# Transformer block with forget-gate attention, top-k sparse attention, gating and feed-forward

A Trainium2 kernel in Tile, and a series of changes to it. Each change is traced through the code, then its result is given.

Float32 operands are split into `F32R` high and low parts, and `mm3` forms each product from three matmuls that accumulate in one PSUM bank. An indexer loop builds the score tiles `SM`, from which 256 keys per row are kept, by bisection for row blocks 5 to 7 and by repeated maxima for blocks 2 to 4. The attention phase steps through 64 units of `weigh` and `average`, interleaved on the tensor engine with the projections and gates of `filler`, and parks its outputs in the DRAM tiles `odr` and `gdr`. The branch products, the first layer norm and a feed-forward in seven-product block form follow; the second feed-forward matrix runs as seven passes over operands from `abd` and `wfo`, and `closing` combines them and stores the rows. Tile derives the waits from the accesses to each tile, slots are shared by tag, and `tc.manual_schedule` sets the tensor engine's order in the attention phase and from the first layer norm onward.

## The inputs

The reference program's inputs, by name, type and shape:

~~~text
x: float32 [1, 1024, 1024]
w_in: float32 [1, 1024, 5712]
b_forget: float32 [1, 8]
w_branch_a: float32 [1, 512, 1024]
w_branch_b: float32 [1, 512, 1024]
w_out: float32 [1, 1024, 1024]
ln1_g: float32 [1, 1024]
ln1_b: float32 [1, 1024]
w_ffn_in: float32 [1, 1024, 5632]
w_ffn_out: float32 [1, 2816, 1024]
ln2_g: float32 [1, 1024]
ln2_b: float32 [1, 1024]
~~~

## The kernel

This version passes the check below.

~~~python
from contextlib import ExitStack
from itertools import chain
import concourse.bass as bass
import concourse.tile as tile
from concourse import mybir
from concourse._compat import with_exitstack
F32 = mybir.dt.float32
F32R = mybir.dt.float32r
BF = mybir.dt.bfloat16
I32 = mybir.dt.int32
AF = mybir.ActivationFunctionType
OP = mybir.AluOpType
AX = mybir.AxisListType
PS = bass.MemoryType.PSUM
DR = bass.MemoryType.DRAM
L = 1024
D = 1024
KT = 8
H = 8
NB = 8
FC = 22
ALPHA = 2.0 ** 0.25
LN_EPS = 1e-5
NEG = -1e30
SENT = -3e38
BIG = 2.0 ** 100
TOPK = 256
IDXT = 7
LAG = 2
W = (1, 1, 1, 1)
PW = 512
BIS = ((7, 6, 5),)
IDX_SCALE = (8 ** -0.5) * (64 ** -0.5)
NMM, NT = 2, 2
AHEAD, LASTC, HURRY = 3, 8, 100
NG = (1, 1, 2, 2, 2, 2, 2, 4)
ORDER = (3, 0, 2, 1)
PHB, PLB = 3, 3
A1 = (1, 2, 2, 2)
VD, LEAD, KSEL = 4, 5, 31
C_FQ, C_FK, C_FV, C_DQ, C_DK, C_DV, C_IQ, C_GA, C_GB, C_MISC = 0, 4, 8, 12, 16, 20, 24, 28, 36, 44
@with_exitstack
def trunk_kernel(ctx: ExitStack, tc: tile.TileContext, xT, xn, wt, wbr, wout, wfi, wfo,
                 lnp, bf, alq, alk, out):
    nc = tc.nc
    te, dve, act, pool, sp = nc.tensor, nc.vector, nc.scalar, nc.gpsimd, nc.sync
    def open_pool(name, bufs=1, **kw):
        s = ExitStack()
        p = s.enter_context(tc.tile_pool(name=name, bufs=bufs, reuse_waits="tile", **kw))
        return p, s
    cst, _c = open_pool("cst")
    ctx.enter_context(_c)
    dram, _d = open_pool("dram", space=DR)
    ctx.enter_context(_d)
    wp, _w = open_pool("wp")
    ctx.enter_context(_w)
    xm, _x = open_pool("xm")
    def f(ap):
        return ap.bitcast(F32)
    jp = wp.tile([128, 128], I32, name="jp", tag="wraw", bufs=2)
    pool.iota(jp, pattern=[[1, 128]], base=0, channel_multiplier=-1)
    identf = cst.tile([128, 128], F32, name="identf")
    dve.tensor_scalar(identf, jp, 0.0, None, op0=OP.is_equal)
    identb = cst.tile([128, 128], BF, name="identb")
    dve.tensor_copy(identb, identf)
    cmask = cst.tile([128, 128], BF, name="cmask")
    dve.tensor_scalar(cmask, jp, 0.0, NEG, op0=OP.is_gt, op1=OP.mult)
    sgn = cst.tile([128, 6, 8], F32, name="sgn")
    wab = cst.tile([128, 6, 8], F32, name="wab")
    epsb = cst.tile([128, 1], F32, name="epsb")
    dve.memset(epsb, LN_EPS)
    def load_w(src, hi=None, lo=None):
        raw = wp.tile([128, 1024], F32, name="wraw", tag="wraw", bufs=2)
        sp.dma_start(raw, src)
        if hi is None:
            hi = wp.tile([128, 1024], F32R, name="whi", tag="whi", bufs=2)
            lo = wp.tile([128, 1024], F32R, name="wlo", tag="wlo", bufs=2)
        act.activation(hi, raw, AF.Copy)
        pool.tensor_tensor(lo, raw, f(hi), op=OP.subtract)
        return hi, lo
    def mm3(ps, terms, first=True, last=True):
        n = len(terms)
        for i, (ah, al, bh, bl) in enumerate(terms):
            te.matmul(ps, ah, bh, start=(first and i == 0), stop=False)
            te.matmul(ps, al, bh, start=False, stop=False)
            te.matmul(ps, ah, bl, start=False, stop=(last and i == n - 1))
    XH, XL = [], []
    for h in range(2):
        XH.append(xm.tile([128, KT, 512], F32R, name=f"xh{h}", tag="x", bufs=4))
        XL.append(xm.tile([128, KT, 512], F32R, name=f"xl{h}", tag="x", bufs=4))
    def proj_half(ps, w, half, m=128, c0=0, n=512):
        hi, lo = w
        mm3(ps, [(hi[:, k * 128:k * 128 + m], lo[:, k * 128:k * 128 + m],
                  XH[half][:, k, c0:c0 + n], XL[half][:, k, c0:c0 + n]) for k in range(KT)])
    psA, _psA = open_pool("psA", space=PS)
    def ps_mm():
        return psA.tile([128, 512], F32, name="mm", tag="mm", bufs=NMM)
    def ps_s(nch):
        return psA.tile([128, nch, 512], F32, name="S", tag=f"S{nch}", bufs=1)
    odr = [dram.tile([4, 128, L], F32, name=f"odr{b}") for b in range(2)]
    gdr = [dram.tile([8, 128, L], F32, name=f"gdr{b}") for b in range(2)]
    fbd = dram.tile([H, 8, L], F32, name="fbd")
    ald = dram.tile([H, 2, L], F32, name="ald")
    alkd = dram.tile([2, L], F32, name="alkd")
    ydr = [dram.tile([128, D], F32, name=f"ydr{t}") for t in range(NB)]
    PAIRS = FC // 2
    abd = [[dram.tile([128, 2, 512], F32, name=f"abd{p}_{j}") for j in range(PAIRS)] for p in range(8)]
    mk, _mk = open_pool("mk")
    SM = {i: mk.tile([128, 128 * (i + 1)], F32, name=f"sm{i}") for i in range(2, 8)}
    stk, _stk = open_pool("stk")
    idx, _idx = open_pool("idx")
    def load_raw(src):
        raw = wp.tile([128, 1024], F32, name="wraw", tag="wraw", bufs=2)
        sp.dma_start(raw, src)
        return raw
    def split_w(raw, eng):
        hi = wp.tile([128, 1024], F32R, name="whi", tag="whi", bufs=2)
        lo = wp.tile([128, 1024], F32R, name="wlo", tag="wlo", bufs=2)
        act.activation(hi, raw, AF.Copy)
        eng.tensor_tensor(lo, raw, f(hi), op=OP.subtract)
        return hi, lo
    rawm = load_raw(wt[C_MISC])
    for h in range(2):
        for k in range(KT):
            xr = idx.tile([128, 512], F32, name="xr", tag=("t4", "r")[k % 2], bufs=(4, 3)[k % 2])
            sp.dma_start(xr, xT[k][:, h * 512:h * 512 + 512])
            act.activation(XH[h][:, k, :], xr, AF.Copy)
            dve.tensor_tensor(XL[h][:, k, :], xr, f(XH[h][:, k, :]), op=OP.subtract)
            if h == 0 and k == 0:
                whm, wlm = split_w(rawm, dve)
        if h == 0:
            raw0 = load_raw(wt[C_IQ])
    ik1 = idx.tile([128, L], F32R, name="ik1")
    ik2 = idx.tile([128, L], F32R, name="ik2")
    iwT = idx.tile([8, L], F32, name="iwT", tag="t4", bufs=4)
    bft = cst.tile([128, 1], F32, name="bft")
    sp.dma_start(bft[32:40], bf)
    z = idx.tile([128, L], F32, name="z", tag="t4", bufs=4)
    for h in range(2):
        s = slice(h * 512, h * 512 + 512)
        ps = ps_mm()
        proj_half(ps, (whm, wlm), h)
        act.activation(ik1[64:128, s], ps[64:128], AF.Copy)
        dve.tensor_tensor(ik2[64:128, s], ps[64:128], f(ik1[64:128, s]), op=OP.subtract)
        act.activation(iwT[0:8, s], ps[0:8], AF.Copy, scale=IDX_SCALE)
        dve.tensor_scalar(z[32:40, s], ps[32:40], bft[32:40], None, op0=OP.add)
    sp.dma_start(f(ik1[0:64]), f(ik1[64:128]))
    sp.dma_start(f(ik2[0:64]), f(ik2[64:128]))
    pw = psA.tile([128, 6, 8], F32, name="pw", tag="T", bufs=NT)
    for b in range(6):
        te.transpose(pw[:, b, :], iwT[0:8, (b + 2) * 128:(b + 3) * 128], identf[0:8, 0:8])
    act.activation(wab, pw, AF.Abs)
    act.activation(sgn, pw, AF.Sign)
    R = slice(32, 40)
    def t4(name):
        return idx.tile([128, L], F32, name=name, tag="t4", bufs=4)
    e = t4("e")
    act.activation(e[R], z[R], AF.Abs)
    act.activation(e[R], e[R], AF.Exp, scale=-1.0)
    u = t4("u")
    dve.tensor_scalar(u[R], e[R], 1.0, None, op0=OP.add)
    ln = t4("ln")
    act.activation(ln[R], u[R], AF.Ln)
    dve.scalar_tensor_tensor(e[R], u[R], 1.0, e[R], op0=OP.subtract, op1=OP.subtract)
    act.activation(u[R], ln[R], AF.Exp, scale=-1.0)
    dve.tensor_tensor(e[R], e[R], u[R], op=OP.mult)
    dve.tensor_tensor(ln[R], ln[R], e[R], op=OP.subtract)
    dve.scalar_tensor_tensor(z[R], z[R], 0.0, ln[R], op0=OP.min, op1=OP.subtract)
    one = idx.tile([128, 128], F32, name="one")
    dve.memset(one, 1.0)
    cs = e
    for b in range(NB):
        s = slice(b * 128, b * 128 + 128)
        dve.tensor_tensor_scan(cs[R, s], one[R], z[R, s], 0.0, op0=OP.mult, op1=OP.add)
    tot = cst.tile([128, NB], F32, name="tot")
    off = cst.tile([128, NB], F32, name="off")
    dve.tensor_copy(tot[R], cs[R].rearrange("p (b t) -> p b t", b=NB)[:, :, 127])
    dve.tensor_tensor_scan(off[R], one[R, :NB], tot[R], 0.0, op0=OP.mult, op1=OP.add)
    dve.tensor_tensor(off[R], off[R], tot[R], op=OP.subtract)
    dve.tensor_tensor(cs[R].rearrange("p (b t) -> p b t", b=NB),
                      cs[R].rearrange("p (b t) -> p b t", b=NB),
                      off[R][:, :, None].to_broadcast([8, NB, 128]), op=OP.add)
    rr = [idx.tile([128, L], F32R, name=f"rr{i}", tag="t4", bufs=4) for i in range(2)]
    act.activation(rr[0][R], cs[R], AF.Copy)
    dve.tensor_tensor(rr[1][R], cs[R], f(rr[0][R]), op=OP.subtract)
    sp.dma_start(fbd[:, 0, :], f(rr[0][R]))
    sp.dma_start(fbd[:, 1, :], f(rr[1][R]))
    r2 = [idx.tile([128, L], F32R, name=f"r2{i}", tag="t4", bufs=4) for i in range(2)]
    for i in range(2):
        act.activation(r2[i][R], f(rr[i][R]), AF.Copy, scale=-1.0)
        sp.dma_start(fbd[:, 6 + i, :], f(r2[i][R]))
    on = idx.tile([128, L], F32R, name="on", tag="t4", bufs=4)
    act.activation(on[R], cs[R], AF.Copy, scale=0.0, bias=1.0)
    for r in (2, 3, 4, 5):
        sp.dma_start(fbd[:, r, :], f(on[R]))
    ar = idx.tile([128, L], F32, name="ar", tag="t4", bufs=4)
    sp.dma_start(ar[0:16], alq)
    sp.dma_start(ar[32:34], alk)
    arr = idx.tile([128, L], F32R, name="arr", tag="t4", bufs=4)
    act.activation(arr[0:16], ar[0:16], AF.Copy)
    act.activation(arr[32:34], ar[32:34], AF.Copy)
    sp.dma_start(ald.rearrange("h r t -> (h r) t"), f(arr[0:16]))
    sp.dma_start(alkd, f(arr[32:34]))
    for c in range(4):
        w = split_w(raw0, pool) if c == 0 else load_w(wt[C_IQ + c])
        iq = [idx.tile([128, 768], F32R, name="iq", tag="iq", bufs=4) for _ in range(2)]
        for q, (half, c0, n, d0) in enumerate(((0, 256, 256, 0), (1, 0, 512, 256))):
            ps = ps_mm()
            proj_half(ps[:, :n], w, half, c0=c0, n=n)
            for a in range(2):
                src = ps[a * 64:a * 64 + 64, :n]
                t = iq[a][:, d0:d0 + n]
                act.activation(t[0:64], src, AF.Copy)
                dve.tensor_tensor(t[64:128], src, f(t[0:64]), op=OP.subtract)
        for a in range(2):
            h = 2 * c + a
            for i in range(2, 8):
                n = 128 * (i + 1)
                nch = 1 if n <= 512 else 2
                m = n // nch
                if nch == 1 and i == 2:
                    S = [psA.tile([128, 512], F32, name="S", tag="O", bufs=1)]
                elif i == IDXT:
                    S = [psA.tile([128, 512], F32, name="S", tag="T", bufs=NT) for _ in range(2)]
                else:
                    S = [ps_s(nch)]
                lq = iq[a][:, (i - 2) * 128:(i - 1) * 128]
                r = idx.tile([128, L], F32, name="r", tag="r", bufs=3)
                rv = r[:, :n].rearrange("p (a b) -> p a b", a=nch)
                for x in range(nch):
                    o = S[x][:, :m] if len(S) == nch == 2 else (S[0][:, x, :m] if nch == 2 or i == 3 else S[0][:, :m])
                    te.matmul(o, lq, ik1[:, x * m:x * m + m], start=True, stop=False)
                    te.matmul(o, lq, ik2[:, x * m:x * m + m], start=False, stop=True)
                    if len(S) == nch:
                        act.activation(rv[:, x], o, AF.Relu, scale=wab[:, i - 2, h:h + 1])
                if len(S) < nch:
                    act.activation(rv, S[0][:, :, :m], AF.Relu, scale=wab[:, i - 2, h:h + 1])
                if h == 0:
                    dve.tensor_scalar(SM[i], r[:, :n], sgn[:, i - 2, h:h + 1], None, op0=OP.mult)
                else:
                    dve.scalar_tensor_tensor(SM[i], r[:, :n], sgn[:, i - 2, h:h + 1], SM[i],
                                             op0=OP.mult, op1=OP.add)
    for i in range(2, 8):
        dg = SM[i][:, i * 128:]
        pool.affine_select(dg, dg, pattern=[[-1, 128]], base=0, channel_multiplier=1,
                           compare_op=OP.is_ge, fill=NEG)
    _idx.close()
    def select_by_max(i):
        for _ in range(TOPK // 8):
            m8 = mk.tile([128, 8], F32, name="m8", tag="m8", bufs=2)
            dve.max(m8, SM[i])
            dve.match_replace(SM[i], m8, SM[i], SENT)
        dve.tensor_scalar(SM[i], SM[i], SENT, -BIG, op0=OP.not_equal, op1=OP.mult)
    def select_by_bisection(blocks, tag):
        nb = len(blocks)
        def st(n, dt=I32):
            return mk.tile([128, nb], dt, name=f"{n}{tag}")
        u, mp, nt, a, u1, v1, t = (st(n) for n in ("u", "mp", "nt", "a", "u1", "v1", "t"))
        s, thr, k = (st(n, F32) for n in ("s", "thr", "k"))
        for x, i in enumerate(blocks):
            dve.memset(thr[:, x:x + 1], float(2 * TOPK - 1 - 128 * (i + 1)))
        def count(bias):
            for x, i in enumerate(blocks):
                j = at.tile([128, L], BF, name="junk", tag="junk", bufs=1)
                act.activation(j[:, :128 * (i + 1)], SM[i], AF.Sign, bias=bias(x), accum_out=s[:, x:x + 1])
            dve.tensor_tensor(a, s, thr, op=OP.is_ge)
        count(lambda x: 0.0)
        dve.tensor_scalar(u, a, 31, None, op0=OP.logical_shift_left)
        dve.tensor_scalar(mp, a, 1, None, op0=OP.subtract)
        dve.tensor_scalar(mp, mp, 0x7FFFFFFF, None, op0=OP.bitwise_and)
        for b in range(30, -1, -1):
            dve.scalar_tensor_tensor(nt, u, 1 << b, mp, op0=OP.bitwise_or, op1=OP.bitwise_xor)
            count(lambda x: f(nt)[:, x:x + 1])
            dve.scalar_tensor_tensor(u, a, b, u, op0=OP.logical_shift_left, op1=OP.bitwise_or)
        dve.tensor_scalar(u1, u, 0xFFFF, None, op0=OP.bitwise_and)
        dve.tensor_scalar(u1, u1, 1, None, op0=OP.add)
        dve.tensor_scalar(t, u, 16, None, op0=OP.logical_shift_right)
        dve.tensor_scalar(v1, u1, 16, None, op0=OP.logical_shift_right)
        dve.tensor_tensor(t, t, v1, op=OP.add)
        dve.tensor_scalar(u1, u1, 0xFFFF, None, op0=OP.bitwise_and)
        dve.scalar_tensor_tensor(u1, t, 16, u1, op0=OP.logical_shift_left, op1=OP.bitwise_or)
        dve.tensor_scalar(mp, mp, -0x80000000, None, op0=OP.bitwise_xor)
        dve.tensor_tensor(v1, u1, mp, op=OP.bitwise_xor)
        for x, i in enumerate(blocks):
            j = at.tile([128, L], BF, name="junk", tag="junk", bufs=1)
            dve.tensor_scalar(j[:, :128 * (i + 1)], SM[i], f(v1)[:, x:x + 1], 0.0, op0=OP.is_ge, op1=OP.add,
                              accum_out=s[:, x:x + 1])
        dve.tensor_scalar(a, s, float(TOPK), None, op0=OP.is_ge)
        dve.tensor_scalar(a, a, 31, 31, op0=OP.logical_shift_left, op1=OP.arith_shift_right)
        dve.tensor_tensor(v1, u, u1, op=OP.bitwise_xor)
        dve.tensor_tensor(v1, v1, a, op=OP.bitwise_and)
        dve.tensor_tensor(v1, v1, u, op=OP.bitwise_xor)
        dve.tensor_tensor(v1, v1, mp, op=OP.bitwise_xor)
        dve.tensor_scalar(t, v1, 0x7FFFFFFF, None, op0=OP.bitwise_and)
        dve.tensor_scalar(k, f(t), 2.0 ** -126, None, op0=OP.is_ge)
        dve.tensor_tensor(k, k, f(v1), op=OP.mult)
        for x, i in enumerate(blocks):
            S, ki, ci = SM[i], k[:, x:x + 1], s[:, x:x + 1]
            j = at.tile([128, L], BF, name="junk", tag="junk", bufs=1)
            dve.tensor_scalar(j[:, :128 * (i + 1)], S, ki, 0.0, op0=OP.is_gt, op1=OP.add, accum_out=ci)
            dve.tensor_scalar(ci, ci, -1.0, float(TOPK), op0=OP.mult, op1=OP.add)
            for c in range(0, 128 * (i + 1), 512):
                m = min(512, 128 * (i + 1) - c)
                Sc = S[:, c:c + m]
                e = at.tile([128, 512], BF, name="e", tag="e")[:, :m]
                cum = at.tile([128, 512], F32, name="cum", tag="cum")[:, :m]
                dve.tensor_scalar(e, Sc, ki, None, op0=OP.is_equal)
                dve.tensor_tensor_scan(cum, e, e, 0.0, op0=OP.add, op1=OP.max)
                dve.scalar_tensor_tensor(e, cum, ci, e, op0=OP.is_le, op1=OP.mult)
                if c + m < 128 * (i + 1):
                    dve.tensor_tensor(ci, ci, cum[:, m - 1:m], op=OP.subtract)
                dve.scalar_tensor_tensor(Sc, Sc, ki, e, op0=OP.is_gt, op1=OP.add)
                dve.tensor_scalar(Sc, Sc, BIG, BIG, op0=OP.mult, op1=OP.subtract)
    at, _at = open_pool("at")
    def proj_steps(ps, w, half):
        hi, lo = w
        for k in range(KT):
            mm3(ps, [(hi[:, k * 128:k * 128 + 128], lo[:, k * 128:k * 128 + 128],
                      XH[half][:, k], XL[half][:, k])], k == 0, k == KT - 1)
            yield
    def gate(br, c):
        w = load_w(wt[(C_GA, C_GB)[br] + c])
        for h in range(2):
            ps = ps_mm()
            yield from proj_steps(ps, w, h)
            g = at.tile([128, 512], F32, name="g", tag="g", bufs=2)
            act.activation(g, ps, AF.Tanh, scale=0.5)
            sp.dma_start(gdr[br][c, :, h * 512:h * 512 + 512], g)
    def project(br, pr, made):
        qc, kc, vc = ((C_FQ, C_FK, C_FV), (C_DQ, C_DK, C_DV))[br]
        T = [[stk.tile([128, L], F32R, name=nm, tag=nm, bufs=3) for nm in ("Q1", "K1", "Q2", "K2")]
             for _ in range(2)]
        w = load_w(wt[qc + pr])
        for h in range(2):
            s = slice(h * 512, h * 512 + 512)
            ps = ps_mm()
            yield from proj_steps(ps, w, h)
            for a in range(2):
                Q1 = T[a][0]
                src = ps[a * 64:a * 64 + 64]
                act.activation(Q1[0:64, s], src, AF.Copy, scale=0.125)
                dve.scalar_tensor_tensor(Q1[64:128, s], src, 0.125, f(Q1[0:64, s]),
                                         op0=OP.mult, op1=OP.subtract)
        w = load_w(wt[kc + pr])
        for h in range(2):
            s = slice(h * 512, h * 512 + 512)
            ps = ps_mm()
            yield from proj_steps(ps, w, h)
            for a in range(2):
                K1, K2 = T[a][1], T[a][3]
                src = ps[a * 64:a * 64 + 64]
                act.activation(K1[0:64, s], src, AF.Copy)
                dve.tensor_tensor(K2[0:64, s], src, f(K1[0:64, s]), op=OP.subtract)
        for a in range(2):
            hd = 2 * pr + a
            Q1, K1, Q2, K2 = T[a]
            sp.dma_start(f(Q2[0:64]), f(Q1[0:64]))
            sp.dma_start(f(K1[64:128]), f(K1[0:64]))
            if br == 0:
                sp.dma_start(f(Q2[64:68]), fbd[hd, 0:4])
                sp.dma_start(f(K2[64:68]), fbd[hd, 4:8])
            else:
                sp.dma_start(f(Q2[64:66]), ald[hd])
                sp.dma_start(f(K2[64:66]), alkd)
        V = [at.tile([128, NB, 128], F32R, name="V", tag="V", bufs=3) for _ in range(2)]
        made += [t + [v] for t, v in zip(T, V)]
        w = load_w(wt[vc + pr])
        vT = []
        def turn_v(h):
            tv = ps_mm().rearrange("p (t c) -> p t c", t=4)
            for t in range(4):
                te.transpose(tv[:, t, :], vT[h][:, t * 128:t * 128 + 128], identf)
            for a in range(2):
                src = tv[:, :, a * 64:a * 64 + 64]
                hv = V[a][:, h * 4:h * 4 + 4, 0:64]
                act.activation(hv, src, AF.Copy)
                dve.tensor_tensor(V[a][:, h * 4:h * 4 + 4, 64:128], src, f(hv), op=OP.subtract)
        for h in range(2):
            ps = ps_mm()
            for k, _ in enumerate(proj_steps(ps, w, h)):
                if h and k == VD:
                    turn_v(0)
                yield
            vT.append(at.tile([128, 512], F32, name="vT", tag="g", bufs=2))
            act.activation(vT[h], ps, AF.Copy)
        late.append(lambda: turn_v(1))
    def weigh(br, G, P, Q1, K1, Q2, K2):
        nb = 4 if br == 0 else 2
        if True:
            for i in (2 * G, 2 * G + 1):
                n = 128 * (i + 1)
                nn = max(n, 256)
                nch = 1 if n <= 512 else 2
                m = nn // nch
                S = ps_s(nch)
                qs = slice(i * 128, i * 128 + 128)
                diag = br == 0 or i < 2
                d0 = i * 128 - (nch - 1) * m
                for x in range(nch):
                    ks = slice(x * m, x * m + m)
                    te.matmul(S[:, x, :m], Q1[:, qs], K1[:, ks], start=True, stop=False)
                    if diag and x == nch - 1:
                        te.matmul(S[:, x, d0:d0 + 128], identb, cmask, start=False, stop=False)
                    te.matmul(S[:, x, :m], Q2[:64 + nb, qs], K2[:64 + nb, ks], start=False, stop=True)
                m = n // nch
                Sv = S[:, :nch, :m]
                p = at.tile([128, L], F32, name="p", tag="p", bufs=4)[:, :n]
                pv = p.rearrange("p (a b) -> p a b", a=nch)
                st = at.tile([128, 4], F32, name="st", tag="st", bufs=6)
                if diag:
                    dve.tensor_reduce(st[:, 1:2], Sv, axis=AX.XY, op=OP.max, negate=True)
                    act.activation(pv, Sv, AF.Exp, bias=st[:, 1:2], accum_out=st[:, 2:3])
                else:
                    dve.tensor_tensor_reduce(pv, Sv, SM[i].rearrange("p (a b) -> p a b", a=nch), 1.0, SENT,
                                             op0=OP.add, op1=OP.max, accum_out=st[:, 0:1])
                    dve.tensor_scalar(st[:, 1:2], st[:, 0:1], -1.0, None, op0=OP.mult)
                    act.activation(p, p, AF.Exp, bias=st[:, 1:2], accum_out=st[:, 2:3])
                dve.reciprocal(st[:, 3:4], st[:, 2:3])
                for c in range(0, n, PW):
                    pc = p[:, c:min(n, c + PW)]
                    pool.tensor_scalar(pc, pc, st[:, 3:4], 1.0, op0=OP.mult, op1=OP.mult)
                P.append(p)
                yield
    def average(br, hd, G, P, V):
        if True:
            O = psA.tile([128, 256], F32, name="O", tag="O", bufs=1)
            def turn(y):
                T = psA.tile([128, 512], F32, name="T", tag="T", bufs=NT)
                ph = at.tile([128, 512], F32R, name="ph", tag="ph", bufs=PHB)
                pl = at.tile([128, 512], F32R, name="pl", tag="pl", bufs=PLB)
                last = y == G
                blocks = [(1, 0, 0), (2, 0, 1), (3, 1, 1)] if last else \
                    [(0, 0, 0), (1, 0, 1), (2, 1, 0), (3, 1, 1)]
                if last:
                    blocks = [(2, 0, 0), (3, 0, 1), (1, 1, 1)]
                    c = 128
                    pool.memset(f(ph[:, 0:128]), 0.0)
                    pool.memset(f(pl[:, 0:128]), 0.0)
                else:
                    c = 0
                for s, jj, qq in blocks:
                    j = 2 * y + jj
                    te.transpose(T[:, s * 128:s * 128 + 128], P[qq][:, j * 128:j * 128 + 128], identf)
                act.activation(ph[:, c:], T[:, c:], AF.Copy)
                dve.tensor_tensor(pl[:, c:], T[:, c:], f(ph[:, c:]), op=OP.subtract)
                return last, ph, pl
            def gather(y, last, ph, pl):
                for jj in range(2):
                    j = 2 * y + jj
                    r0 = ((1 - jj) if last else jj) * 256
                    te.matmul(O, V[:, j, :], ph[:, r0:r0 + 256], start=(j == 0), stop=False)
                    te.matmul(O, V[:, j, :], pl[:, r0:r0 + 256], start=False, stop=(last and jj == 1))
            ready = []
            for y in range(G + 1):
                ready.append(turn(y))
                yield
                if len(ready) > LAG:
                    gather(y - LAG, *ready.pop(0))
                    if y < G or ready:
                        yield
            while ready:
                gather(G + 1 - len(ready), *ready.pop(0))
                if ready:
                    yield
            o = at.tile([64, 256], F32, name="o", tag="o", bufs=3)
            act.activation(o, O[64:128], AF.Copy)
            dve.tensor_tensor(o, O[0:64], o, op=OP.add)
            r0 = (hd % 2) * 64
            sp.dma_start(odr[br][hd // 2, r0:r0 + 64, G * 256:G * 256 + 256], o)
            yield
    gates = [gate(br, c) for br in range(2) for c in range(8)]
    units = [[] for _ in range(8)]
    late = []
    def filler():
        count = 0
        for n in range(8):
            for g in [gates.pop(0) for _ in range(NG[n])] + \
                    ([project(*divmod(n + 1, 4), units[n + 1])] if n < 7 else []):
                for _ in g:
                    count += 1
                    if late and count >= VD:
                        late.pop()()
                    yield
                count = 0
        while late:
            late.pop()()
    total = [16 * g + (48 if n < 7 else 0) for n, g in enumerate(NG)]
    done = [0]
    def fill(work, upto):
        while done[0] < upto:
            done[0] += 1
            next(work, None)
    def scores(k, P):
        n, a, G = todo[k]
        return weigh(n // 4, G, P, *units[n][a][:4])
    todo = [(n, a, G) for n in range(8) for a in range(2) for G in ORDER]
    order = tc.manual_schedule(engines={te.engine})
    order.__enter__()
    for _ in project(0, 0, units[0]):
        pass
    work = filler()
    P = []
    for _ in scores(0, P):
        fill(work, done[0] + LEAD)
    lead = done[0]
    for k, (n, a, G) in enumerate(todo):
        Pn = []
        ahead = scores(k + 1, Pn) if k < 63 else iter(())
        back = average(n // 4, 2 * (n % 4) + a, G, P, units[n][a][4])
        nb = 2 * (G + 1)
        slots = [back] * nb
        slots.insert(A1[G], ahead)
        slots.insert(0, ahead)
        if k == KSEL:
            for blocks in BIS:
                select_by_bisection(blocks, blocks[0])
            for i in range(2, 8):
                if not any(i in blocks for blocks in BIS):
                    select_by_max(i)
        at0 = done[0]
        part = sum(W[g] for _, _, g in todo[8 * n:k + 1])
        goal = sum(total[:n]) + total[n] * part // (2 * sum(W)) + lead * (64 - k) // 64
        for x, g in enumerate(slots):
            next(g, None)
            fill(work, at0 + (goal - at0) * (x + 1) // len(slots))
        for g in (ahead, back):
            for _ in g:
                pass
        P = Pn
    for _ in work:
        pass
    order.__exit__(None, None, None)
    _at.close()
    _psA.close()
    psB, _psB = open_pool("psB", space=PS)
    def ps_b():
        return psB.tile([128, 512], F32, name="ob", tag="ob", bufs=4)
    _stk.close()
    _mk.close()
    bp, _bp = open_pool("bp")
    wo, _wo = open_pool("wo", side="right")
    WOH, WOL = [], []
    for k in range(KT):
        WOH.append(wo.tile([128, D], F32R, name=f"woh{k}"))
        WOL.append(wo.tile([128, D], F32R, name=f"wol{k}"))
    def load_raw_b(src, shape):
        raw = bp.tile(shape, F32, name="braw", tag="braw", bufs=2)
        sp.dma_start(raw, src)
        return raw
    def load_o(o, br, s):
        for k in range(0, 4, 2):
            raw = load_raw_b(odr[br][k:k + 2, :, s].rearrange("k p t -> p k t"), [128, 2, 512])
            act.activation(o[:, 0, k:k + 2], raw, AF.Copy)
            dve.tensor_tensor(o[:, 1, k:k + 2], raw, f(o[:, 0, k:k + 2]), op=OP.subtract)
    def load_wb(br, c2):
        raw = load_raw(wbr[br, c2])
        wh, wl = (wp.tile([128, 1024], F32R, name=n, tag=n, bufs=2) for n in ("whi", "wlo"))
        act.activation(wh, raw, AF.Copy)
        pool.tensor_tensor(wl[:, 0:512], raw[:, 0:512], f(wh[:, 0:512]), op=OP.subtract)
        dve.tensor_tensor(wl[:, 512:1024], raw[:, 512:1024], f(wh[:, 512:1024]), op=OP.subtract)
        return wh, wl
    MH, ML, WB = [None] * 2, [None] * 2, [None] * 2
    for h in (1, 0):
        s = slice(h * 512, h * 512 + 512)
        if h:
            O = [xm.tile([128, 2, 4, 512], F32R, name=f"oh{br}", tag="x", bufs=4) for br in range(2)]
        else:
            O = [bp.tile([128, 2, 4, 512], F32R, name=f"ol{br}") for br in range(2)]
        MH[h] = xm.tile([128, KT, 512], F32R, name=f"mh{h}", tag="x", bufs=4)
        ML[h] = xm.tile([128, KT, 512], F32R, name=f"ml{h}", tag="x", bufs=4)
        load_o(O[0], 0, s)
        load_o(O[1], 1, s)
        for c2 in (range(4) if h else range(3, -1, -1)):
            m = []
            for br in range(2):
                if h or c2 < 3:
                    with tc.high_priority(offset=HURRY):
                        WB[br] = load_wb(br, c2)
                wh, wl = WB[br]
                for x in range(2):
                    c = 2 * c2 + x
                    g = bp.tile([128, 512], F32, name="g", tag="g", bufs=7)
                    sp.dma_start(g, gdr[br][c, :, s])
                    ps = ps_b()
                    mm3(ps, [(wh[:, b0:b0 + 128], wl[:, b0:b0 + 128], O[br][:, 0, k], O[br][:, 1, k])
                             for k, b0 in enumerate(range(x * 512, x * 512 + 512, 128))])
                    dve.scalar_tensor_tensor(g, g, 1.0, ps, op0=OP.add, op1=OP.mult)
                    m.append(g)
                    if br:
                        dve.tensor_tensor(g, g, m[x], op=OP.add)
                        act.activation(MH[h][:, c], g, AF.Copy, scale=0.5)
                        dve.scalar_tensor_tensor(ML[h][:, c], g, 0.5, f(MH[h][:, c]),
                                                 op0=OP.mult, op1=OP.subtract)
            k = c2 + 4 * (1 - h)
            raw = load_raw_b(wout[k * 128:k * 128 + 128], [128, 1024])
            act.activation(WOH[k], raw, AF.Copy)
            pool.tensor_tensor(WOL[k], raw, f(WOH[k]), op=OP.subtract)
    _bp.close()
    order = tc.manual_schedule(engines={te.engine})
    order.__enter__()
    fin, _fin = open_pool("fin")
    TOK = [(t + 4) % NB for t in range(NB)]
    Y = [fin.tile([128, D], F32, name=f"y{t}") for t in range(NB)]
    for t in range(NB):
        sp.dma_start(Y[t], xn[TOK[t] * 128:TOK[t] * 128 + 128])
    def ln_vec(pool_, i):
        v = pool_.tile([128, D], F32, name=f"ln{i}")
        sp.dma_start(v, lnp[i:i + 1].to_broadcast([128, D]))
        return v
    def add_half(y, ns, ps, bs, n):
        dve.scalar_tensor_tensor(y[:, ns], y[:, ns], ALPHA, ps, op0=OP.mult, op1=OP.add)
        dve.bn_stats(bs[:, n, :], y[:, ns])
    def layer_norm(pool_, y, bs, g, b, spread=False):
        mv = pool_.tile([128, 6], F32, name="mv", tag="mv", bufs=2)
        dve.bn_aggr(mv[:, 0:2], bs)
        act.activation(mv[:, 2:3], mv[:, 1:2], AF.Sqrt, bias=epsb)
        dve.reciprocal(mv[:, 3:4], mv[:, 2:3])
        dve.tensor_scalar(mv[:, 4:5], mv[:, 1:2], LN_EPS, mv[:, 3:4], op0=OP.add, op1=OP.mult)
        dve.scalar_tensor_tensor(mv[:, 5:6], mv[:, 4:5], -0.5, mv[:, 3:4], op0=OP.mult, op1=OP.mult)
        dve.scalar_tensor_tensor(mv[:, 4:5], mv[:, 5:6], 1.5, mv[:, 3:4], op0=OP.add, op1=OP.mult)
        for n in range(2):
            ns = slice(n * 512, n * 512 + 512)
            dve.scalar_tensor_tensor(y[:, ns], y[:, ns], mv[:, 0:1], g[:, ns], op0=OP.subtract, op1=OP.mult)
            if spread:
                act.activation(y[:, ns], y[:, ns], AF.Copy, scale=mv[:, 4:5])
                pool.tensor_tensor(y[:, ns], y[:, ns], b[:, ns], op=OP.add)
            else:
                dve.scalar_tensor_tensor(y[:, ns], y[:, ns], mv[:, 4:5], b[:, ns], op0=OP.mult, op1=OP.add)
            yield ns
    def turn(src, h, l):
        tp = psB.tile([128, 4, 128], F32, name="tp", tag="tp", bufs=4)
        for k in range(4):
            te.transpose(tp[:, k, :], src[:, k * 128:k * 128 + 128], identf)
        act.activation(h, tp, AF.Copy)
        dve.tensor_tensor(l, tp, f(h), op=OP.subtract)
    x0h = xm.tile([128, KT, 512], F32R, name="x0h", tag="x", bufs=4)
    x0l = xm.tile([128, KT, 512], F32R, name="x0l", tag="x", bufs=4)
    x1h = xm.tile([128, KT, 512], F32R, name="x1h", tag="x", bufs=4)
    x1l = xm.tile([128, KT, 512], F32R, name="x1l", tag="x", bufs=4)
    B11, B21 = ((x0h[:, q * 4:q * 4 + 4], x0l[:, q * 4:q * 4 + 4]) for q in range(2))
    B22, T1 = ((x1h[:, q * 4:q * 4 + 4], x1l[:, q * 4:q * 4 + 4]) for q in range(2))
    def first_half(t):
        s = slice(t * 128, t * 128 + 128)
        for q, (h, l) in enumerate((B11, B21)):
            turn(Y[t][:, q * 512:q * 512 + 512], h[:, :, s], l[:, :, s])
    def sums(t, eng):
        a, b = slice(0, 512), slice(512, 1024)
        y, z = Y[t], Y[t + 4]
        r = fin.tile([128, 512], F32, name="r2", tag="r2", bufs=4)
        eng.tensor_tensor(y[:, a], z[:, a], y[:, a], op=OP.subtract)
        eng.tensor_tensor(r, z[:, b], y[:, a], op=OP.subtract)
        eng.tensor_tensor(z[:, a], z[:, b], z[:, a], op=OP.subtract)
        eng.tensor_tensor(y[:, b], y[:, b], r, op=OP.subtract)
        return [(r, T2), (z[:, a], T3), (y[:, a], T1), (z[:, b], B22), (y[:, b], T4)]
    g1, b1 = ln_vec(fin, 0), ln_vec(fin, 1)
    T2, T3, T4 = [], [], []
    made = []
    for t in range(NB):
        half, c0 = divmod(TOK[t] * 128, 512)
        bs = fin.tile([128, 2, 6], F32, name="bs", tag="bs", bufs=2)
        for n in range(2):
            ns = slice(n * 512, n * 512 + 512)
            ps = ps_b()
            mm3(ps, [(MH[half][:, k, c0:c0 + 128], ML[half][:, k, c0:c0 + 128],
                      WOH[k][:, ns], WOL[k][:, ns]) for k in range(KT)])
            add_half(Y[t], ns, ps, bs, n)
        for _ in layer_norm(fin, Y[t], bs, g1, b1):
            pass
        sp.dma_start(ydr[t], Y[t])
        if t >= 4:
            first_half(t - 4)
            made.append(sums(t - 4, pool if t < 7 else dve))
    _wo.close()
    ffr, _ffr = open_pool("ffr", side="right")
    for T, n in ((T2, "t2"), (T3, "t3"), (T4, "t4")):
        T += [ffr.tile([128, 4, 512], F32R, name=f"{n}{x}") for x in "hl"]
    turns = [(src, [v[:, :, t * 128:t * 128 + 128] for v in T]) for t, m in enumerate(made) for src, T in m]
    def some_turns(n):
        for src, (h, l) in turns[:n]:
            turn(src, h, l)
        del turns[:n]
    ring = [(wp, "whi", 2), (wp, "wlo", 2), (wp, "whi", 2), (wp, "wlo", 2)] + [(ffr, "ws", 2)] * 2
    def slot():
        at_ = ring.pop(0)
        ring.append(at_)
        return at_[0].tile([128, 2, 512], F32R, name="w", tag=at_[1], bufs=at_[2])
    def split(s, raw):
        act.activation(s[:, 0], raw, AF.Copy)
        pool.tensor_tensor(s[:, 1], raw, f(s[:, 0]), op=OP.subtract)
    def product(ps, w, x, first=True, last=True):
        mm3(ps, [(w[:, 0, k * 128:k * 128 + 128], w[:, 1, k * 128:k * 128 + 128], x[0][:, k], x[1][:, k])
                 for k in range(4)], first, last)
    def c11(bank, w, between=None):
        ps = bank()
        product(ps, w[0], B11)
        u = ffr.tile([128, 2, 512], F32, name="u", tag="u", bufs=AHEAD)
        act.activation(u[:, 0], ps, AF.Copy)
        if between:
            between()
        ps = bank()
        product(ps, w[1], B21)
        dve.tensor_tensor(u[:, 1], ps, u[:, 0], op=OP.add)
        act.activation(u[:, 1], u[:, 1], AF.Silu)
        return u
    ahead = []
    some_turns(4)
    for c in range(AHEAD):
        raw = load_raw(wfi[c])
        w = [slot(), slot()]
        split(w[0], raw[:, 0:512])
        split(w[1], raw[:, 512:1024])
        ahead.append(c11(ps_b, w, lambda: some_turns(4)))
        some_turns(4)
    _fin.close()
    _psB.close()
    psC, _psC = open_pool("psC", space=PS)
    def ps_c():
        return psC.tile([128, 512], F32, name="pb", tag="pb", bufs=8)
    ffl, _ffl = open_pool("ffl")
    ring[0:0] = [(ffl, "wt0", 1)]
    ring += [(ffl, f"wt{k}", 1) for k in range(1, 4)]
    for c in range(FC):
        g = load_raw(wfi[c])
        up = ffl.tile([128, 1024], F32, name="wup", tag="wup", bufs=2)
        sp.dma_start(up, wfi[FC + c])
        g1_, g2_, u1_, u2_ = g[:, 0:512], g[:, 512:1024], up[:, 0:512], up[:, 512:1024]
        new = c >= len(ahead)
        a11, a12 = (slot(), slot()) if new else (None, None)
        s2, s3, s1, s4, a22 = (slot() for _ in range(5))
        r1, r2, r3, r4 = (ffl.tile([128, 512], F32, name="ss", tag="ss", bufs=4) for _ in range(4))
        dve.tensor_tensor(r1, u1_, u2_, op=OP.add)
        dve.tensor_tensor(r2, r1, g1_, op=OP.subtract)
        dve.tensor_tensor(r3, g1_, u1_, op=OP.subtract)
        dve.tensor_tensor(r4, g2_, r2, op=OP.subtract)
        if new:
            split(a11, g1_)
            split(a12, g2_)
        split(s2, r2)
        split(s3, r3)
        split(s1, r1)
        split(s4, r4)
        split(a22, u2_)
        u = c11(ps_c, (a11, a12)) if new else ahead[c]
        h = ffl.tile([128, 2, 512], F32, name="h", tag="h", bufs=3)
        U, sg, h0, h1 = u[:, 0], u[:, 1], h[:, 0], h[:, 1]
        def add(to, w, x, *more):
            ps = ps_c()
            product(ps, w, x)
            for o, i in ((to, to), *more) if to is not None else more:
                dve.tensor_tensor(o, ps, i, op=OP.add)
        add(U, s2, T2)
        add(None, s3, T3, (h0, U))
        add(None, s1, T1, (h1, h0), (U, U))
        add(U, s4, B22)
        act.activation(U, U, AF.Silu)
        add(h0, a22, T4)
        dve.tensor_tensor(h1, h1, U, op=OP.mult)
        dve.tensor_tensor(h0, h0, sg, op=OP.mult)
        j, x = divmod(c, 2)
        cols = slice(x * 256, x * 256 + 256)
        wb = ffl.tile([128, 4, 256], F32, name="wb", tag="wb", bufs=1)
        for y in range(2):
            rows = wfo[(2 * j + y) * 128:(2 * j + y + 1) * 128]
            sp.dma_start(wb[:, 2 * y:2 * y + 2], rows.rearrange("p (a n) -> p a n", a=2)[:, :, cols])
        b11, b12, b21, b22 = (wb[:, y] for y in range(4))
        dve.tensor_tensor(b11, b12, b11, op=OP.subtract)
        dve.tensor_tensor(b12, b22, b12, op=OP.subtract)
        dve.tensor_tensor(b22, b22, b11, op=OP.subtract)
        dve.tensor_tensor(b21, b21, b22, op=OP.subtract)
        for p, b in ((5, b11), (7, b12), (6, b22), (4, b21)):
            sp.dma_start(abd[p][j][:, 1, cols], b)
        if x == 0:
            even, even_u = h, U
            continue
        a11, a21, a12, a22 = even[:, 0], even[:, 1], h0, h1
        for p, a in ((1, a11), (2, a12), (4, a22)):
            sp.dma_start(abd[p][j][:, 0], a)
        q2, q3, q4 = U, sg, even_u
        dve.tensor_tensor(q3, a11, a21, op=OP.subtract)
        dve.tensor_tensor(a21, a21, a22, op=OP.add)
        dve.tensor_tensor(q2, a21, a11, op=OP.subtract)
        dve.tensor_tensor(q4, a12, q2, op=OP.subtract)
        for p, a in ((7, q3), (5, a21), (6, q2), (3, q4)):
            sp.dma_start(abd[p][j][:, 0], a)
    _ffl.close()
    _ffr.close()
    _psC.close()
    fe, _fe = open_pool("fe")
    fy, _fy = open_pool("fy", side="right")
    psD, _psD = open_pool("psD", space=PS)
    fring = []
    def prepare(p, j):
        k = len(fring)
        fring.append(None)
        if k % 2 == 0:
            big = xm.tile([128, 2, 4, 512], F32R, name="fs", tag="x", bufs=4) if k // 2 % 6 < 4 else \
                fe.tile([128, 2, 4, 512], F32R, name="fs", tag="fs", bufs=2)
            fring[k] = big
        s = fring[k - k % 2][:, k % 2]
        if 2 <= k < 6:
            raw = f(wp.tile([128, 1024], F32R, name="w", tag=("whi", "wlo")[k % 2], bufs=2))
        elif k < 7 or k % 3 == 0:
            raw = wp.tile([128, 1024], F32, name="wraw", tag="wraw", bufs=2)
        else:
            raw = fe.tile([128, 1024], F32, name="fraw", tag="fraw", bufs=4)
        if p > 3:
            sp.dma_start(raw, abd[p][j].rearrange("p a n -> p (a n)"))
        else:
            r0, c0 = (2 * j + (p > 1)) * 128, (p > 2) * 512
            sp.dma_start(raw[:, 512:1024], wfo[r0:r0 + 128, c0:c0 + 512])
            sp.dma_start(raw[:, 0:512], abd[p][j][:, 0])
        act.activation(s[:, 0:2].rearrange("p a n -> p (a n)"), raw, AF.Copy)
        dve.tensor_tensor(s[:, 2], raw[:, 0:512], f(s[:, 0]), op=OP.subtract)
        pool.tensor_tensor(s[:, 3], raw[:, 512:1024], f(s[:, 1]), op=OP.subtract)
        return s[:, 0], s[:, 2], s[:, 1], s[:, 3]
    def step(acc, t, tiles, j):
        s = slice(t * 128, t * 128 + 128)
        mm3(acc[t], [(ah[:, s], al[:, s], bh, bl) for ah, al, bh, bl in tiles], j == 0, j + len(tiles) == PAIRS)
    us = [fy.tile([128, 512], F32, name=f"us{t}") for t in range(4)]
    bss = [fy.tile([128, 2, 6], F32, name=f"bs{t}") for t in range(NB)]
    yt, V2 = [], []
    ha, hb = slice(0, 512), slice(512, 1024)
    def scaled(o, i):
        dve.scalar_tensor_tensor(o, o, ALPHA, i, op0=OP.mult, op1=OP.add)
    def plus(o, ps, a=None):
        dve.tensor_tensor(o, ps, o if a is None else a, op=OP.add)
    def closing(p, t, ps):
        y, z = (yt + [None] * NB)[t:t + 5:4]
        u, bs, bz = us[t], bss[t], bss[t + 4]
        if p == 1:
            act.activation(u, ps, AF.Copy)
        elif p == 2:
            scaled(y[:, ha], ps)
            plus(y[:, ha], u)
            dve.bn_stats(bs[:, 0, :], y[:, ha])
        elif p == 6:
            plus(u, ps)
            scaled(z[:, ha], u)
        elif p == 5:
            v = fy.tile([128, 512], F32, name="v", tag="v", bufs=2)
            plus(v, ps, u)
            scaled(y[:, hb], v)
            scaled(z[:, hb], v)
        elif p == 3:
            plus(y[:, hb], ps)
            dve.bn_stats(bs[:, 1, :], y[:, hb])
            for ns in layer_norm(fy, y, bs, *V2, True):
                sp.dma_start(out[TOK[t] * 128:TOK[t] * 128 + 128, ns], y[:, ns])
        elif p == 7:
            plus(z[:, hb], ps)
            dve.bn_stats(bz[:, 1, :], z[:, hb])
            plus(z[:, ha], ps)
        else:
            plus(z[:, ha], ps)
            dve.bn_stats(bz[:, 0, :], z[:, ha])
            for ns in layer_norm(fy, z, bz, *V2, t < 2):
                sp.dma_start(out[t * 128:t * 128 + 128, ns], z[:, ns])
    for p in (1, 2, 6, 5, 3, 7, 4):
        acc = [psD.tile([128, 512], F32, name="acc", tag="acc", bufs=8) for _ in range(4)]
        tiles = []
        for j in range(PAIRS):
            if j == 8 and p in (2, 6):
                for t in range(4):
                    yt.append(fy.tile([128, D], F32, name=f"y{len(yt)}"))
                    sp.dma_start(yt[-1], ydr[len(yt) - 1])
            elif j == 4 and p == 5:
                V2.extend((ln_vec(fy, 2), ln_vec(fy, 3)))
            if p == 1 and j < 6:
                with tc.high_priority(offset=HURRY):
                    tiles.append(prepare(p, j))
            else:
                tiles.append(prepare(p, j))
            if p != 4 or j < PAIRS - LASTC:
                for t in range(4):
                    step(acc, t, tiles[j:], j)
        for t in range(4):
            if p == 4:
                step(acc, t, tiles[PAIRS - LASTC:], PAIRS - LASTC)
            closing(p, t, acc[t])
    order.__exit__(None, None, None)
    _psD.close()
    _fe.close()
    _x.close()
    _fy.close()
def _layout(i):
    import numpy as np
    def chunks(w):
        k, n = w.shape
        return w.reshape(k // 128, 128, n // 128, 128).transpose(2, 1, 0, 3)
    x = np.asarray(i["x"])[0]
    w = np.asarray(i["w_in"])[0]
    misc = np.zeros((1024, 128), w.dtype)
    misc[:, 0:8] = w[:, 3656:3664]
    misc[:, 32:40] = w[:, 1536:1544]
    misc[:, 64:128] = w[:, 3592:3656]
    tr = np.concatenate([w[:, 0:1536], w[:, 1544:3080], w[:, 3080:3592], w[:, 3664:5712], misc], axis=1)
    wt = chunks(tr).reshape(-1, 128, 1024)
    wbr = np.stack([chunks(np.asarray(i[n])[0]) for n in ("w_branch_a", "w_branch_b")])
    wbr = wbr.reshape(2, 4, 2, 128, 512).transpose(0, 1, 3, 2, 4).reshape(2, 4, 128, 1024)
    wfi = chunks(np.asarray(i["w_ffn_in"])[0]).reshape(-1, 128, 1024)
    lnp = np.stack([np.asarray(i[n])[0] for n in ("ln1_g", "ln1_b", "ln2_g", "ln2_b")])
    t = np.arange(1024, dtype=np.float32)
    alq = np.zeros((16, 1024), np.float32)
    for h in range(8):
        alq[2 * h] = -(2.0 ** -(h + 1)) * t
        alq[2 * h + 1] = 2.0 ** -(h + 1)
    alk = np.stack([np.ones(1024, np.float32), t])
    return {"xT": x.T, "xn": x, "wt": wt, "wbr": wbr, "wout": np.asarray(i["w_out"])[0],
            "wfi": wfi, "wfo": np.asarray(i["w_ffn_out"])[0], "lnp": lnp,
            "bf": np.asarray(i["b_forget"]).reshape(8, 1), "alq": alq, "alk": alk}
def kernel(**inputs):
    import numpy as _np
    import concourse.bacc as _bacc
    import concourse.tile as _tile
    from concourse import mybir as _mybir
    from concourse.bass_utils import run_bass_kernel_spmd as _run
    nc = _bacc.Bacc("TRN2", target_bir_lowering=False, num_devices=1)
    arrays, args = {}, {}
    for name, a in _layout(inputs).items():
        a = _np.ascontiguousarray(a)
        arrays[f"in_{name}_dram"] = a
        args[name] = nc.dram_tensor(f"in_{name}_dram", a.shape, _mybir.dt.from_np(a.dtype),
                                    kind="ExternalInput").ap()
    args["xT"] = args["xT"].rearrange("(k p) t -> k p t", p=128)
    o = nc.dram_tensor("out_0_dram", (1024, 1024), _mybir.dt.float32, kind="ExternalOutput").ap()
    with _tile.TileContext(nc) as tc:
        trunk_kernel(tc, **args, out=o)
    r = _run(nc, [arrays], core_ids=[0])
    return r.results[0]["out_0_dram"].reshape(1, 1024, 1024)
~~~

## The check

Each version is built for the chip and then run in the instruction-level simulator with its race detector on. The run must end, and the outputs must be finite and agree with the reference within bounds. A version can fail by a data race (a PSUM bank conflict among them), a semaphore race, a deadlock, NaN or inf, wrong values, a read of memory that it has not written, or a refusal by the build. The simulator fills memory that was never written with NaN and refuses most reads of bytes that still belong to an earlier tile. Tile gives a tile its slot at its first write; tiles of one tag take their slots in the order in which the code first writes them, while other ready work may be reordered; a deadlock over slots is found when the kernel is built.

## Change 1, to the kernel above

~~~diff
--- before.py
+++ after.py
@@ -33,7 +33,7 @@
 IDX_SCALE = (8 ** -0.5) * (64 ** -0.5)
 NMM, NT = 2, 2
 AHEAD, LASTC, HURRY = 3, 8, 100
-NG = (1, 1, 2, 2, 2, 2, 2, 4)
+NG = (1, 1, 1, 2, 2, 2, 2, 4)
 ORDER = (3, 0, 2, 1)
 PHB, PLB = 3, 3
 A1 = (1, 2, 2, 2)
@@ -201,6 +201,18 @@
     act.activation(arr[32:34], ar[32:34], AF.Copy)
     sp.dma_start(ald.rearrange("h r t -> (h r) t"), f(arr[0:16]))
     sp.dma_start(alkd, f(arr[32:34]))
+    def proj_steps(ps, w, half):
+        hi, lo = w
+        for k in range(KT):
+            mm3(ps, [(hi[:, k * 128:k * 128 + 128], lo[:, k * 128:k * 128 + 128],
+                  XH[half][:, k], XL[half][:, k])], k == 0, k == KT - 1)
+            yield
+    def half_gate(br, c, w, h, tile):
+        ps = ps_mm()
+        yield from proj_steps(ps, w, h)
+        g = tile()
+        act.activation(g, ps, AF.Tanh, scale=0.5)
+        sp.dma_start(gdr[br][c, :, h * 512:h * 512 + 512], g)
     for c in range(4):
         w = split_w(raw0, pool) if c == 0 else load_w(wt[C_IQ + c])
         iq = [idx.tile([128, 768], F32R, name="iq", tag="iq", bufs=4) for _ in range(2)]
@@ -212,6 +224,10 @@
                 t = iq[a][:, d0:d0 + n]
                 act.activation(t[0:64], src, AF.Copy)
                 dve.tensor_tensor(t[64:128], src, f(t[0:64]), op=OP.subtract)
+        if c == 0:
+            wg = load_w(wt[C_GA])
+        first = half_gate(0, 0, wg, c, lambda: idx.tile([128, L], F32, name="r", tag="r", bufs=3)[:, :512]) \
+            if c < 2 else iter(())
         for a in range(2):
             h = 2 * c + a
             for i in range(2, 8):
@@ -240,6 +256,10 @@
                 else:
                     dve.scalar_tensor_tensor(SM[i], r[:, :n], sgn[:, i - 2, h:h + 1], SM[i],
                                              op0=OP.mult, op1=OP.add)
+                if a or i > 4:
+                    next(first, None)
+        for _ in first:
+            pass
     for i in range(2, 8):
         dg = SM[i][:, i * 128:]
         pool.affine_select(dg, dg, pattern=[[-1, 128]], base=0, channel_multiplier=1,
@@ -312,20 +332,10 @@
                 dve.scalar_tensor_tensor(Sc, Sc, ki, e, op0=OP.is_gt, op1=OP.add)
                 dve.tensor_scalar(Sc, Sc, BIG, BIG, op0=OP.mult, op1=OP.subtract)
     at, _at = open_pool("at")
-    def proj_steps(ps, w, half):
-        hi, lo = w
-        for k in range(KT):
-            mm3(ps, [(hi[:, k * 128:k * 128 + 128], lo[:, k * 128:k * 128 + 128],
-                      XH[half][:, k], XL[half][:, k])], k == 0, k == KT - 1)
-            yield
     def gate(br, c):
         w = load_w(wt[(C_GA, C_GB)[br] + c])
         for h in range(2):
-            ps = ps_mm()
-            yield from proj_steps(ps, w, h)
-            g = at.tile([128, 512], F32, name="g", tag="g", bufs=2)
-            act.activation(g, ps, AF.Tanh, scale=0.5)
-            sp.dma_start(gdr[br][c, :, h * 512:h * 512 + 512], g)
+            yield from half_gate(br, c, w, h, lambda: at.tile([128, 512], F32, name="g", tag="g", bufs=2))
     def project(br, pr, made):
         qc, kc, vc = ((C_FQ, C_FK, C_FV), (C_DQ, C_DK, C_DV))[br]
         T = [[stk.tile([128, L], F32R, name=nm, tag=nm, bufs=3) for nm in ("Q1", "K1", "Q2", "K2")]
@@ -468,7 +478,7 @@
             r0 = (hd % 2) * 64
             sp.dma_start(odr[br][hd // 2, r0:r0 + 64, G * 256:G * 256 + 256], o)
             yield
-    gates = [gate(br, c) for br in range(2) for c in range(8)]
+    gates = [gate(br, c) for br in range(2) for c in range(8)][1:]
     units = [[] for _ in range(8)]
     late = []
     def filler():
@@ -854,18 +864,18 @@
             plus(z[:, ha], ps)
             dve.bn_stats(bz[:, 0, :], z[:, ha])
             for ns in layer_norm(fy, z, bz, *V2, t < 2):
-                sp.dma_start(out[t * 128:t * 128 + 128, ns], z[:, ns])
+                sp.dma_start(out[(t + 4) * 128:(t + 5) * 128, ns], z[:, ns])
     for p in (1, 2, 6, 5, 3, 7, 4):
         acc = [psD.tile([128, 512], F32, name="acc", tag="acc", bufs=8) for _ in range(4)]
         tiles = []
         for j in range(PAIRS):
-            if j == 8 and p in (2, 6):
+            if j == 4 and p in (2, 6):
                 for t in range(4):
                     yt.append(fy.tile([128, D], F32, name=f"y{len(yt)}"))
                     sp.dma_start(yt[-1], ydr[len(yt) - 1])
             elif j == 4 and p == 5:
                 V2.extend((ln_vec(fy, 2), ln_vec(fy, 3)))
-            if p == 1 and j < 6:
+            if p == 1 and j < 5:
                 with tc.high_priority(offset=HURRY):
                     tiles.append(prepare(p, j))
             else:
~~~

The change moves the first gate chunk into the indexer loop, shortens `gates`, lowers one entry of `NG`, loads `yt` earlier, narrows the high-priority loads, and edits the output rows in the last branch of `closing`. Two things are to be checked: whether `wg` keeps its `whi` and `wlo` slots until both calls of `half_gate` have read it, and whether the rows that `closing` stores for `z` are that tile's tokens.

The first writes of tag `whi` come in this order: `whm`, the `w` of `c == 0`, `wg`, the `w` of `c == 1`, the `w` of `c == 2`. With `bufs=2`, `wg` takes a slot freed by an earlier tile, and the `w` of `c == 2` is the first that can need the slot of `wg`; `wlo` runs the same way. `next(first, None)` runs three times for `a == 0` and six times for `a == 1`, which covers eight steps and the store, and `for _ in first:` drains what is left. Both readers of `wg` therefore stand before the write of `c == 2`, and the slot waits for them.

`TOK` is `(t + 4) % NB`, so tiles 0 to 3 hold token blocks 4 to 7 and tiles 4 to 7 hold blocks 0 to 3. In `closing`, `z` is `yt[t + 4]`, which is token block `t`. The new store sends it to `out[(t + 4) * 128:(t + 5) * 128, ns]`, rows 512 to 1023, the rows that the `p == 3` branch already stores from `y`. No other line writes `out`. Rows 0 to 511 are never written and read back as NaN.

Verdict: it produces NaN or inf.

Result: the version produced NaN or inf.

~~~text
output 0 (1, 1024, 1024): relative error nan (under 2e-2 is asked for); farthest at (0, 0, 0): nan for 3.7252049446105957; 524288 of 1048576 elements are not finite
~~~

## Change 2, to the kernel above

~~~diff
--- before.py
+++ after.py
@@ -32,7 +32,7 @@
 BIS = ((7, 6, 5),)
 IDX_SCALE = (8 ** -0.5) * (64 ** -0.5)
 NMM, NT = 2, 2
-AHEAD, LASTC, HURRY = 3, 8, 100
+AHEAD, LASTC, HURRY = 2, 6, 100
 NG = (1, 1, 2, 2, 2, 2, 2, 4)
 ORDER = (3, 0, 2, 1)
 PHB, PLB = 3, 3
~~~

The change lowers `AHEAD` from 3 to 2 and `LASTC` from 8 to 6. Two things are to be checked: whether all entries of `turns` are issued before `fin` closes and `T2`, `T3` and `T4` are read, and whether two `u` buffers and the shifted `ring` order let every tile, `even_u` included, live until its last reader.

`sums` returns five entries for each of four token tiles, so `turns` holds 20. `some_turns(4)` runs once before the loop and twice in each of two trips: 4 + 2 × 8 = 20. All entries are issued before `_fin.close()`. Until then `c11` multiplies its weights only by `B11` and `B21`, which `first_half` filled; `T2`, `T3` and `T4` are first read in the `FC` loop.

The two `u` tiles belong to `c` 0 and 1. The third is made at `c == 2`, after the code of `c == 1` that writes `q4 = even_u` and stores it. For every later `u` likewise, the last readers of the one two trips back stand earlier in code, so two slots suffice. Four `slot()` calls rotate `ring` to begin with both `ws` entries; with `wt0` to `wt3` it has ten entries, each tag listed as often as its `bufs`. A trip takes at most seven, split and multiplied in one order, so reuse waits only for earlier splits and matmuls.

With `LASTC` 6, pass 4 steps `j` 0 to 4 in the loop and 5 to 10 at the end. Those six tiles lie in four pair tiles of six available, and 5 + 6 equals `PAIRS`.

Verdict: it passes the check.

Result: the version passed the check.

## Change 3, to the kernel above

~~~diff
--- before.py
+++ after.py
@@ -32,7 +32,7 @@
 BIS = ((7, 6, 5),)
 IDX_SCALE = (8 ** -0.5) * (64 ** -0.5)
 NMM, NT = 2, 2
-AHEAD, LASTC, HURRY = 3, 8, 100
+AHEAD, LASTC, HURRY = 3, 10, 100
 NG = (1, 1, 2, 2, 2, 2, 2, 4)
 ORDER = (3, 0, 2, 1)
 PHB, PLB = 3, 3
@@ -552,14 +552,7 @@
             raw = load_raw_b(odr[br][k:k + 2, :, s].rearrange("k p t -> p k t"), [128, 2, 512])
             act.activation(o[:, 0, k:k + 2], raw, AF.Copy)
             dve.tensor_tensor(o[:, 1, k:k + 2], raw, f(o[:, 0, k:k + 2]), op=OP.subtract)
-    def load_wb(br, c2):
-        raw = load_raw(wbr[br, c2])
-        wh, wl = (wp.tile([128, 1024], F32R, name=n, tag=n, bufs=2) for n in ("whi", "wlo"))
-        act.activation(wh, raw, AF.Copy)
-        pool.tensor_tensor(wl[:, 0:512], raw[:, 0:512], f(wh[:, 0:512]), op=OP.subtract)
-        dve.tensor_tensor(wl[:, 512:1024], raw[:, 512:1024], f(wh[:, 512:1024]), op=OP.subtract)
-        return wh, wl
-    MH, ML, WB = [None] * 2, [None] * 2, [None] * 2
+    MH, ML = [None] * 2, [None] * 2
     for h in (1, 0):
         s = slice(h * 512, h * 512 + 512)
         if h:
@@ -570,13 +563,14 @@
         ML[h] = xm.tile([128, KT, 512], F32R, name=f"ml{h}", tag="x", bufs=4)
         load_o(O[0], 0, s)
         load_o(O[1], 1, s)
-        for c2 in (range(4) if h else range(3, -1, -1)):
+        for c2 in range(4):
             m = []
             for br in range(2):
-                if h or c2 < 3:
-                    with tc.high_priority(offset=HURRY):
-                        WB[br] = load_wb(br, c2)
-                wh, wl = WB[br]
+                raw = load_raw(wbr[br, c2])
+                wh, wl = (wp.tile([128, 1024], F32R, name=n, tag=n, bufs=2) for n in ("whi", "wlo"))
+                act.activation(wh, raw, AF.Copy)
+                pool.tensor_tensor(wl[:, 0:512], raw[:, 0:512], f(wh[:, 0:512]), op=OP.subtract)
+                dve.tensor_tensor(wl[:, 512:1024], raw[:, 512:1024], f(wh[:, 512:1024]), op=OP.subtract)
                 for x in range(2):
                     c = 2 * c2 + x
                     g = bp.tile([128, 512], F32, name="g", tag="g", bufs=7)
@@ -656,7 +650,7 @@
     T2, T3, T4 = [], [], []
     made = []
     for t in range(NB):
-        half, c0 = divmod(TOK[t] * 128, 512)
+        half, c0 = divmod(t * 128, 512)
         bs = fin.tile([128, 2, 6], F32, name="bs", tag="bs", bufs=2)
         for n in range(2):
             ns = slice(n * 512, n * 512 + 512)
@@ -717,8 +711,7 @@
     def ps_c():
         return psC.tile([128, 512], F32, name="pb", tag="pb", bufs=8)
     ffl, _ffl = open_pool("ffl")
-    ring[0:0] = [(ffl, "wt0", 1)]
-    ring += [(ffl, f"wt{k}", 1) for k in range(1, 4)]
+    ring[0:0] = [(ffl, f"wt{k}", 1) for k in range(4)]
     for c in range(FC):
         g = load_raw(wfi[c])
         up = ffl.tile([128, 1024], F32, name="wup", tag="wup", bufs=2)
@@ -727,7 +720,7 @@
         new = c >= len(ahead)
         a11, a12 = (slot(), slot()) if new else (None, None)
         s2, s3, s1, s4, a22 = (slot() for _ in range(5))
-        r1, r2, r3, r4 = (ffl.tile([128, 512], F32, name="ss", tag="ss", bufs=4) for _ in range(4))
+        r1, r2, r3, r4 = (ffl.tile([128, 512], F32, name="ss", tag="ss", bufs=5) for _ in range(4))
         dve.tensor_tensor(r1, u1_, u2_, op=OP.add)
         dve.tensor_tensor(r2, r1, g1_, op=OP.subtract)
         dve.tensor_tensor(r3, g1_, u1_, op=OP.subtract)
@@ -770,12 +763,12 @@
         for p, b in ((5, b11), (7, b12), (6, b22), (4, b21)):
             sp.dma_start(abd[p][j][:, 1, cols], b)
         if x == 0:
-            even, even_u = h, U
+            even = h
             continue
         a11, a21, a12, a22 = even[:, 0], even[:, 1], h0, h1
         for p, a in ((1, a11), (2, a12), (4, a22)):
             sp.dma_start(abd[p][j][:, 0], a)
-        q2, q3, q4 = U, sg, even_u
+        q2, q3, q4 = (ffl.tile([128, 512], F32, name="ss", tag="ss", bufs=5) for _ in range(3))
         dve.tensor_tensor(q3, a11, a21, op=OP.subtract)
         dve.tensor_tensor(a21, a21, a22, op=OP.add)
         dve.tensor_tensor(q2, a21, a11, op=OP.subtract)
~~~

The change raises `LASTC` to 10, loads branch weights inline, always counts `c2` upward, reorders `ring`, gives `q2`, `q3` and `q4` `ss` tiles, and indexes `MH` and `ML` by `t`. Two things are to be checked: whether ten prepared tiles can be held in the `x` and `fs` slots together, and whether the `MH` columns added to `Y[t]` belong to the tokens loaded there.

`prepare` is called 77 times, and pass 4 covers `k` 66 to 76. With `LASTC` 10 only `j == 0` is stepped in the loop, so `k` 67 to 76 are held together. They lie in pair tiles 33 to 38. Modulo 6, pairs 33, 36, 37 and 38 use tag `x`, which has four slots, and pairs 34 and 35 use `fs`, which has two. Pairs 30 to 32, whose `x` slots are taken over, were read in pass 7. The ten tiles fit, and 1 + 10 equals `PAIRS`, so the accumulation is closed.

`Y[t]` is loaded from `xn[TOK[t] * 128:TOK[t] * 128 + 128]`, with `TOK` equal to 4, 5, 6, 7, 0, 1, 2, 3. `MH[h]` is built from `odr` and `gdr` columns `h * 512` to `h * 512 + 511`, so its columns are tokens in natural order. `divmod(t * 128, 512)` at `t == 4` gives `half` 1 and `c0` 0, tokens 512 to 639, while `Y[4]` holds tokens 0 to 127. `add_half` adds the two. Every one of the eight tiles mixes a token with the branch output of a token 512 away, and `out` row 0 is among the wrong rows.

Verdict: it gives wrong values.

Result: the version gave wrong values.

~~~text
output 0 (1, 1024, 1024): relative error 1.170e-01 (under 2e-2 is asked for); farthest at (0, 0, 758): -0.4795970320701599 for 2.251365900039673
~~~

## Change 4, to the kernel above

~~~diff
--- before.py
+++ after.py
@@ -797,18 +797,9 @@
                 fe.tile([128, 2, 4, 512], F32R, name="fs", tag="fs", bufs=2)
             fring[k] = big
         s = fring[k - k % 2][:, k % 2]
-        if 2 <= k < 6:
-            raw = f(wp.tile([128, 1024], F32R, name="w", tag=("whi", "wlo")[k % 2], bufs=2))
-        elif k < 7 or k % 3 == 0:
-            raw = wp.tile([128, 1024], F32, name="wraw", tag="wraw", bufs=2)
-        else:
-            raw = fe.tile([128, 1024], F32, name="fraw", tag="fraw", bufs=4)
-        if p > 3:
-            sp.dma_start(raw, abd[p][j].rearrange("p a n -> p (a n)"))
-        else:
-            r0, c0 = (2 * j + (p > 1)) * 128, (p > 2) * 512
-            sp.dma_start(raw[:, 512:1024], wfo[r0:r0 + 128, c0:c0 + 512])
-            sp.dma_start(raw[:, 0:512], abd[p][j][:, 0])
+        raw = wp.tile([128, 1024], F32, name="wraw", tag="wraw", bufs=2) if k < 7 or k % 3 == 0 else \
+            fe.tile([128, 1024], F32, name="fraw", tag="fraw", bufs=4)
+        sp.dma_start(raw, abd[p][j].rearrange("p a n -> p (a n)"))
         act.activation(s[:, 0:2].rearrange("p a n -> p (a n)"), raw, AF.Copy)
         dve.tensor_tensor(s[:, 2], raw[:, 0:512], f(s[:, 0]), op=OP.subtract)
         pool.tensor_tensor(s[:, 3], raw[:, 512:1024], f(s[:, 1]), op=OP.subtract)
@@ -835,7 +826,6 @@
             dve.bn_stats(bs[:, 0, :], y[:, ha])
         elif p == 6:
             plus(u, ps)
-            scaled(z[:, ha], u)
         elif p == 5:
             v = fy.tile([128, 512], F32, name="v", tag="v", bufs=2)
             plus(v, ps, u)
~~~

The change makes `prepare` load every operand pair from `abd` through `wraw` or `fraw` tiles, and removes the `scaled` call on `z[:, ha]` from pass 6 of `closing`. Two things are to be checked: whether both halves of `abd[p][j]` are written for every `p` that `prepare` reads, and whether `z[:, ha]` has received its `ALPHA` scaling and `u` by the time it is normalized.

The `FC` loop is the only writer of `abd`. `abd[p][j][:, 0]` is stored for `p` 1, 2 and 4 and for 7, 5, 6 and 3, so the first half exists for all seven. `abd[p][j][:, 1, cols]` is stored only for `p` 5, 7, 6 and 4, with `cols` 0 to 255 on even `c` and 256 to 511 on odd. For `p` 1, 2 and 3 no line writes the second half; the version it starts from took that operand from `wfo`. The new `sp.dma_start(raw, abd[p][j].rearrange("p a n -> p (a n)"))` copies both halves for every `p`. Pass 1 comes first, and its first call reads `abd[1][0]`, of which 512 of every 1024 elements were never written and hold NaN.

A second fault lies in `closing`. After `plus(u, ps)` in pass 6, nothing scales `z[:, ha]` by `ALPHA` or adds `u` to it; passes 7 and 4 only add their products before `bn_stats` and `layer_norm`. That would make rows 0 to 511 wrong, but it acts from pass 6 on, while the unwritten half is read at the first `prepare` call of pass 1.

Verdict: it produces NaN or inf.

Result: the version produced NaN or inf.

~~~text
NonfiniteError: abd1_0_111 has 65536 nan elements, 50%
~~~
